# A change to a kernel

A Trainium2 kernel in Tile. Each change is traced through the code before it is run; then its result is given, and at the end why.

## The inputs

From the reference program:

~~~python
D_MODEL = 1024
BATCH = 1
SEQ = 1024
DEPTH = 1
N_MEM = 256
Q_BLOCK = 128
RMS_EPS = 1e-6
NEG_INF = -1e30
ROPE_THETA = 10000.0
POS_OFFSET_MAX = 1024
DIFF_HEADS = 8
DIFF_HALF_DIM = 32
DIFF_V_DIM = 2 * DIFF_HALF_DIM
DIFF_QK_WIDTH = DIFF_HEADS * 2 * DIFF_HALF_DIM
DIFF_WIDTH = DIFF_HEADS * DIFF_V_DIM
MLA_HEADS = 8
MLA_Q_RANK = 256
MLA_KV_RANK = 128
MLA_NOPE_DIM = 64
MLA_ROPE_DIM = 32
MLA_QK_DIM = MLA_NOPE_DIM + MLA_ROPE_DIM
MLA_V_DIM = 64
MLA_WIDTH = MLA_HEADS * MLA_V_DIM
MIX_WIDTH = DIFF_WIDTH + MLA_WIDTH
IN_SPLITS = (DIFF_QK_WIDTH,
             2 * DIFF_QK_WIDTH,
             2 * DIFF_QK_WIDTH + DIFF_WIDTH,
             2 * DIFF_QK_WIDTH + DIFF_WIDTH + MLA_Q_RANK,
             2 * DIFF_QK_WIDTH + DIFF_WIDTH + MLA_Q_RANK + MLA_KV_RANK)
IN_PROJ_WIDTH = IN_SPLITS[-1] + MLA_ROPE_DIM
MEM_HEADS = 4
MEM_HEAD_DIM = 128
MEM_WIDTH = MEM_HEADS * MEM_HEAD_DIM
N_GROUPS = 4
EXPERTS_PER_GROUP = 8
N_EXPERTS = N_GROUPS * EXPERTS_PER_GROUP
def setup_inputs(seed=0):
    out = dict(first_inputs(seed))
    for name, value in second_inputs(seed + 1).items():
        if name != "x":
            out[name + "_2"] = value
    return out
def setup_inputs(seed=0):
    import zlib
    import numpy as np
    out = dict(_drawn_inputs(seed))
    spreads = {}
    factors = {'diff_lambda_k2': 7.369,
     'norm_cross_g': 5.804,
     'norm_mem_g': 4.333,
     'b_group_router': 11.488,
     'b_expert_router': 3.342,
     'fox_q_gain_2': 7.179,
     'fox_k_gain_2': 8.0,
     'mlstm_i_bias_2': 200.0,
     'mlstm_h_gain_2': 4.057,
     'swa_q_gain_2': 8.0,
     'swa_k_gain_2': 8.0,
     'swa_sinks_2': 200.0,
     'rel_bias_2': 3.206}
    for name, (base, spread) in spreads.items():
        noise = np.random.default_rng([zlib.crc32(name.encode()), seed]).standard_normal(out[name].shape)
        drawn = base * np.exp(spread * noise) if base else spread * noise
        out[name] = jnp.asarray(drawn.astype(out[name].dtype))
    for name, factor in factors.items():
        out[name] = (out[name] * factor).astype(out[name].dtype)
    return out
~~~

## The kernel

This version passes the check below. Parts that the changes do not touch are left out, as marked.

~~~python
import math
from fractions import Fraction
from contextlib import ExitStack
import numpy as np
import concourse.bass as bass
import concourse.tile as tile
from concourse import mybir
from concourse._compat import with_exitstack
F32 = mybir.dt.float32
F32R = mybir.dt.float32r
I32 = mybir.dt.int32
U32 = mybir.dt.uint32
AF = mybir.ActivationFunctionType
OP = mybir.AluOpType
AX = mybir.AxisListType
PSUM = bass.MemoryType.PSUM
DRAM = bass.MemoryType.DRAM
P = 128
S = 1024
D = 1024
# ... lines 21 to 26 stand in the diff
PI_IN = 3.1415925
INV_FREQ = [float.fromhex(_x) for _x in (
    "0x1.0p+0", "0x1.1feb34p-1", "0x1.43d136p-2", "0x1.6c310ep-3", "0x1.99999ap-4", "0x1.ccab86p-5",
    "0x1.030dc4p-5", "0x1.235a72p-6", "0x1.47ae14p-7", "0x1.708938p-8", "0x1.9e7c6ep-9", "0x1.d22a5p-10",
    "0x1.0624dep-10", "0x1.26d42cp-11", "0x1.4b96bep-12", "0x1.74eea6p-13")]
GAINS = {}
def _gain_cols():
    col = 0
    for name, width in (
        ("norm_mix_g", 8), ("norm_cross_g", 8), ("norm_mem_g", 8), ("norm_ffn_g", 8),
        ("norm_final_g", 8), ("attn_norm_2", 8), ("ffn_norm_2", 8), ("mla_out_g", 4),
# ... lines 38 to 40 left out
    ):
        GAINS[name] = (col, width)
        col += width
    return col
NGAIN = _gain_cols()
class K:
    def __init__(self, ctx, tc, a, out):
# ... lines 48 to 50 left out
        ep = ctx.enter_context
        self.cp = ep(tc.tile_pool(name="cp", bufs=1))
        self.wp = ep(tc.tile_pool(name="wp", bufs=2))
        self.dp = ep(tc.tile_pool(name="dram", bufs=1, space=DRAM))
        self.pp = ep(tc.tile_pool(name="pp", bufs=2, space=PSUM))
    mark = staticmethod(lambda s: None)
# ... lines 57 to 59 left out
    def t(self, pool, shape, dt=F32, tag=None, bufs=None):
        return pool.tile(shape, dt, name=self.nm(tag), tag=tag, bufs=bufs)
    def ps(self, tag="mm", shape=(P, 512), bufs=None):
        return self.pp.tile(list(shape), F32, name=self.nm(tag), tag=tag, bufs=2)
    def hi(self, out, x):
        self.nc.scalar.copy(out, x)
    def lo(self, out, x, h, eng=None):
        (eng or self.nc.vector).tensor_tensor(out, x, h.bitcast(F32), op=OP.subtract)
    def load_w(self, src, kc, f):
        nc = self.nc
        out = []
        for c0 in range(0, kc, 4):
# ... lines 72 to 75 left out
            self.hi(h, raw)
            l = self.t(self.wp, [P, 4, P], F32R, tag="wlo", bufs=4)[:, :n, :f]
            self.lo(l, raw, h, nc.gpsimd)
            out += [(h[:, i], l[:, i]) for i in range(n)]
        return out
    def mm3(self, out, pairs):
        n = len(pairs)
        for i, ((lh, ll), (rh, rl)) in enumerate(pairs):
            self.nc.tensor.matmul(out, lh, rh, start=(i == 0), stop=False)
            self.nc.tensor.matmul(out, lh, rl, start=False, stop=False)
            self.nc.tensor.matmul(out, ll, rh, start=False, stop=(i == n - 1))
    def consts(self):
        nc, a, cp = self.nc, self.a, self.cp
        c = self.c = {}
        for name, shape in (("ident", [P, P]), ("ones", [P, P]), ("halves", [P, 2]), ("tri", [P, P]),
                            ("cmask", [P, P]), ("nmask", [P, P]), ("part", [P, 2]), ("stri", [P, P]), ("iota", [P, P]), ("desc", [P, 8]),
                            ("m128", [P, 7]), ("tok", [P, NB]), ("gains", [P, NGAIN])):
            c[name] = self.t(cp, shape, tag=name)
            nc.sync.dma_start(c[name], a[name])
        for name, src, m in (("identr", "ident", 1.0), ("nmaskr", "cmask", -1.0), ("nonesr", "ones", -1.0)):
            c[name] = self.t(cp, [P, P], F32R, tag=name)
            nc.vector.tensor_scalar(c[name], c[src], m, None, op0=OP.mult)
    def g(self, name, i=0):
        col, _ = GAINS[name]
        return self.c["gains"][:, col + i:col + i + 1]
    def rstd(self, pool, ss, scale, extra=1.0):
        V = self.nc.vector
        n = ss.shape[1]
        v, r, t = (self.t(pool, [P, n], tag=f"rs{x}{n}", bufs=2) for x in "vrt")
        V.tensor_scalar(v, ss, scale, EPS, op0=OP.mult, op1=OP.add)
        V.tensor_scalar(r.bitcast(I32), v.bitcast(I32), -0.5, float(0x5f3759df), op0=OP.mult, op1=OP.add)
        for e in (1.0, 1.0, extra):
            V.tensor_tensor(t, r, r, op=OP.mult)
            V.scalar_tensor_tensor(t, t, -0.5 * e, v, op0=OP.mult, op1=OP.mult)
            V.scalar_tensor_tensor(r, t, 1.5 * e, r, op0=OP.add, op1=OP.mult)
        return r
    def sums(self, sq, cols, tag):
        k = cols.shape[1]
        nb = sq.shape[1] // P
        ps = self.ps(tag)[:, :nb * k]
        for b in range(nb):
            self.nc.tensor.matmul(ps[:, b * k:(b + 1) * k], sq[:, b * P:(b + 1) * P], cols, start=(b == 0), stop=(b == nb - 1))
        return ps
    def rows(self, r, tag):
        n = r.shape[1]
        ps = self.ps(tag)[:, :n * P]
        for b in range(n):
            self.nc.tensor.transpose(ps[:, b * P:(b + 1) * P], r[:, b:b + 1].to_broadcast([P, P]), self.c["ident"])
        return ps
    def norm_part(self, pool, xs, gain, t0, w, hh, hl, half=512, sqb=3, tag="T"):
        nc = self.nc
        nch = len(xs)
        sl = slice(t0, t0 + w)
        acc = None
        for c in range(nch):
            sq = self.t(pool, [P, half], tag="sq", bufs=sqb)[:, :w]
            nc.scalar.activation(sq, xs[c][:, sl], AF.Square)
            if acc is not None:
                nc.vector.tensor_tensor(sq, sq, acc, op=OP.add)
            acc = sq
        r = self.rows(self.rstd(pool, self.sums(acc, self.c["ones"][:, 0:1], tag), 1.0 / (nch * P)), tag)
        for c in range(nch):
            if hl is None:
                nc.vector.scalar_tensor_tensor(hh[c][:, sl], xs[c][:, sl], self.g(gain, c), r, op0=OP.mult, op1=OP.mult)
                continue
            y = self.t(pool, [P, half], tag="ny", bufs=2)[:, :w]
            nc.vector.scalar_tensor_tensor(y, xs[c][:, sl], self.g(gain, c), r, op0=OP.mult, op1=OP.mult)
            self.hi(hh[c][:, sl], y)
            self.lo(hl[c][:, sl], y, hh[c][:, sl], nc.gpsimd if c % 2 else nc.vector)
    def proj_t(self, w, hh, hl, m, ntok, sink):
        kc = len(hh)
        for t0 in range(0, ntok, 512):
            n = min(512, ntok - t0)
            ps = self.ps()[:m, :n]
            self.mm3(ps, [(w[c], (hh[c][:, t0:t0 + n], hl[c][:, t0:t0 + n])) for c in range(kc)])
            sink(ps, t0, n)
# ... lines 152 to 160 left out
    def first(self):
# ... lines 162 to 168 left out
        with ExitStack() as aes:
            des = ExitStack()
            hp = des.enter_context(tc.tile_pool(name="hp", bufs=1, side="right"))
            hh, hl = ([self.t(hp, [P, S], F32R, tag=f"{n}{c}") for c in range(8)] for n in ("hh", "hl"))
            with tc.tile_pool(name="xp1", bufs=2) as xp:
                for t0 in range(0, S, 512):
                    xs = []
# ... lines 176 to 198 left out
            with tc.tile_pool(name="mlad", bufs=1, side="right") as mp:
# ... lines 200 to 220 left out
        with tc.tile_pool(name="outn", bufs=1) as np_:
# ... lines 222 to 237 left out
    def mla_norm(self, tp, mo, t0, pool=None):
# ... lines 239 to 241 left out
    def out_first(self):
        nc, tc, a = self.nc, self.tc, self.a
        with tc.tile_pool(name="mxp", bufs=1, side="right") as mp:
# ... lines 245 to 250 left out
            for c in range(8):
                nc.sync.dma_start(self.xs[c], a["xT"][c * P:(c + 1) * P, :])
                w = self.load_w(a["w_out"][0:512, c * P:(c + 1) * P], 4, P)
                def sink(ps, t0, n):
                    nc.vector.tensor_tensor(self.xs[c][:, t0:t0 + n], ps, self.xs[c][:, t0:t0 + n], op=OP.add)
# ... lines 256 to 270 left out
        ps = self.ps()[:, :2]
# ... lines 272 to 277 left out
    def latents(self, hh, hl, sp):
        nc, a = self.nc, self.a
        for f0, f in ((0, P), (P, P), (2 * P, P), (3 * P, 64)):
            w = self.load_w(a["w_lat"][:, f0:f0 + f], 8, f)
            def sink(ps, t0, n):
                y = self.t(sp, [P, 512], tag="lat", bufs=2)
                nc.scalar.copy(y[:f, :n], ps)
                nc.sync.dma_start(self.lat[f0:f0 + f, t0:t0 + n], y[:f, :n])
            self.proj_t(w, hh, hl, f, S, sink)
    def diff_proj(self, j, hh, hl, sp):
        nc, a = self.nc, self.a
        out = []
        for nmq, off in (("q", 0), ("k", 512)):
            w = self.load_w(a["w_in"][:, off + j * P:off + (j + 1) * P], 8, P)
            d = self.dp.tile([4, P, S], F32, name=self.nm("ds"))
            def sink(ps, t0, n):
                th, tl = (self.t(sp, [P, 512], F32R, tag=t, bufs=3) for t in ("qkh", "qkl"))
                if nmq == "q":
                    for h in range(2):
                        r = slice(64 * h, 64 * h + 64)
                        self.split_scaled(th[r], tl[r], ps[r], -(32 ** -0.5) * 2.0 ** (2 * j + h + 1))
                else:
                    self.hi(th, ps)
                    self.lo(tl, ps, th)
                for r, src in enumerate((th, tl, th, tl) if nmq == "q" else (th, th, tl, tl)):
                    nc.sync.dma_start(d[:, 32 * r:32 * r + 32, t0:t0 + n], src.bitcast(F32))
# ... lines 304 to 309 left out
        nc, V = self.nc, self.nc.vector
# ... lines 311 to 333 left out
                        sps = self.ps("S", (P, S), 2)
# ... lines 335 to 350 left out
        nc, a, V = self.nc, self.a, self.nc.vector
# ... lines 352 to 363 left out
        V.tensor_scalar(n, n, big, None, op0=OP.subtract)
        V.tensor_scalar(nh, n, bigger, None, op0=OP.add)
        V.tensor_scalar(nh, nh, bigger, None, op0=OP.subtract)
        V.tensor_tensor(n, n, nh, op=OP.subtract)
# ... lines 368 to 372 left out
        V.tensor_scalar(n, n, big, None, op0=OP.subtract)
# ... lines 374 to 378 left out
        V.tensor_tensor(n, n, n, op=OP.mult)
# ... lines 380 to 388 left out
                    nc.tensor.transpose(ps[:, i * P:(i + 1) * P], four[:, 4 * q + i].rearrange("p r e -> p (r e)"), self.c["ident"])
# ... lines 390 to 392 left out
    def mla_proj(self, tp):
        nc, a, V = self.nc, self.a, self.nc.vector
# ... lines 395 to 402 left out
        for t0 in range(0, S, 512):
# ... lines 404 to 408 left out
        def pair(w, sh, sl, dst, j, scale):
            th, tl = (self.t(tp, [P, S], F32R, tag=n) for n in ("mth", "mtl"))
            def sink(ps, t0, n):
                self.split_scaled(th[:, t0:t0 + n], tl[:, t0:t0 + n], ps, scale)
# ... lines 413 to 419 left out
        for tt in range(NB):
            ps = self.ps()
            sl = slice(tt * P, tt * P + P)
# ... lines 423 to 434 left out
        V.tensor_tensor(kp, kp, ks, op=OP.add)
# ... lines 436 to 440 left out
        for g in range(2):
# ... lines 442 to 445 left out
            def sink(ps, t0, n):
                z = self.t(tp, [P, 512], tag="qpz")
                V.tensor_tensor(z, ps, sin[:, t0:t0 + n], op=OP.mult)
                V.tensor_tensor(y[:, t0:t0 + n], y[:, t0:t0 + n], z, op=OP.add)
# ... lines 450 to 457 left out
        nc, c, V = self.nc, self.c, self.nc.vector
# ... lines 459 to 486 left out
    def mem_kv(self):
# ... lines 488 to 490 left out
        with tc.tile_pool(name="memp", bufs=1, side="right") as mp:
# ... lines 492 to 508 left out
            for c in range(8):
                wh, wl = self.load_wide(a["w_mem_kv"][c * P:(c + 1) * P, 512:1024])
                for i in range(2):
                    sl = slice(i * P, i * P + P)
# ... lines 513 to 516 left out
    def cross(self):
        self.mark("crossq")
        nc, tc, a, c = self.nc, self.tc, self.a, self.c
        with ExitStack() as es:
# ... lines 521 to 528 left out
            with tc.tile_pool(name="chp", bufs=1, side="right") as hp:
# ... lines 530 to 537 left out
            for t0 in range(0, S, 512):
# ... lines 539 to 541 left out
                for g in range(2):
                    pth, ptl = self.pt_chunks(sp, 8, 4)
                    for i in range(2):
                        qs = slice((2 * g + i) * P, (2 * g + i + 1) * P)
                        sps = self.ps("S", (P, S), 2)
# ... lines 547 to 552 left out
                        for h in range(4):
                            sl = slice(h * 256, (h + 1) * 256)
# ... lines 555 to 559 left out
                        o = self.ps("T")[:, :256]
# ... lines 561 to 577 left out
        nc.vector.tensor_reduce(mx, p, axis=AX.X, op=OP.max)
# ... lines 579 to 583 left out
        nc.vector.tensor_reduce(v, eq, axis=AX.X, op=OP.max)
# ... lines 585 to 589 left out
        nc.vector.tensor_reduce(mx, l, axis=AX.X, op=OP.max)
# ... lines 591 to 593 left out
        nc.vector.tensor_reduce(mx, p, axis=AX.X, op=OP.add)
# ... lines 595 to 597 left out
    def route(self, pool, rp, lg):
        nc, c = self.nc, self.c
        V = nc.vector
# ... lines 601 to 607 left out
        ep = self.softmax_small(rp, el, 8, "e")
# ... lines 609 to 613 left out
        V.tensor_tensor(den, pk[0], pk[1], op=OP.add)
        V.reciprocal(den, den)
        wt = self.t(rp, [P, NB, 2], tag="wt")
        wm = self.t(pool, [P, NB, 2], tag="wm")
        for k in range(2):
            V.tensor_tensor(wt[:, :, k:k + 1], pk[k], den, op=OP.mult)
            V.tensor_tensor(wt[:, :, k:k + 1], wt[:, :, k:k + 1], gg, op=OP.mult)
        of = [self.t(rp, [P, NB, 4, 8], tag=f"of{k}") for k in range(2)]
# ... lines 622 to 625 left out
        V.tensor_tensor(both, fl[0], fl[1], op=OP.add)
# ... lines 627 to 643 left out
        V.tensor_reduce(nv, nov, axis=AX.X, op=OP.add)
# ... lines 645 to 653 left out
        V.tensor_tensor(beg, end, nv, op=OP.subtract)
# ... lines 655 to 657 left out
        V.tensor_reduce(oe[:, 0:16], le, axis=AX.X, op=OP.add)
        V.tensor_scalar(oe[:, 0:16], oe[:, 0:16], 31.0, None, op0=OP.min)
        V.tensor_copy(oe[:, 16:17], end[:, 31:32])
        oei = self.t(pool, [P, 17], I32, tag="oei")
        V.tensor_copy(oei, oe)
        sloti = self.t(pool, [P, 2, NB], I32, tag="sloti")
# ... lines 664 to 667 left out
        for k in range(2):
            pk_, blk, pm, e, b, t = col
            V.tensor_tensor(tmp, fl[k], pos, op=OP.mult)
            V.tensor_reduce(pk_, tmp, axis=AX.X, op=OP.add)
            V.tensor_tensor(tmp, fl[k], beg[:, None, :].to_broadcast([P, NB, 32]), op=OP.mult)
            V.tensor_reduce(b, tmp, axis=AX.X, op=OP.add)
            V.tensor_tensor(ge7, pk_[:, :, None].to_broadcast([P, NB, 7]), m7[:, None, :].to_broadcast([P, NB, 7]), op=OP.is_ge)
            V.tensor_reduce(blk, ge7, axis=AX.X, op=OP.add)
# ... lines 676 to 679 left out
            V.tensor_copy(sloti[:, k], t)
# ... lines 681 to 685 left out
            for tt in range(NB):
                po = self.t(rp, [P, P], tag="po", bufs=2)
                V.tensor_scalar(po, c["iota"], pm[:, tt:tt + 1], None, op0=OP.is_equal)
                bo = self.t(rp, [P, 64], tag="bo", bufs=2)
                V.tensor_scalar(bo[:, 0:48], c["iota"][:, 0:48], b[:, tt:tt + 1], c["tok"][:, tt:tt + 1], op0=OP.is_equal, op1=OP.mult)
                V.tensor_scalar(bo[:, 48:64], c["iota"][:, 32:48], b[:, tt:tt + 1], wt[:, tt, k:k + 1], op0=OP.is_equal, op1=OP.mult)
                nc.tensor.matmul(toks, po, bo, start=(k == 0 and tt == 0), stop=(k == 1 and tt == NB - 1))
            V.tensor_scalar(t, t, -1.0, 1.0, op0=OP.mult, op1=OP.add)
            V.tensor_tensor(wm[:, :, k], wt[:, :, k], t, op=OP.mult)
        tix = self.t(pool, [P, 48], I32, tag="tix")
        V.tensor_copy(tix, toks[:, 0:48])
        ovw = self.t(pool, [P, 32], tag="ovw")
        V.tensor_copy(ovw, toks[:, 32:64])
        return sloti, wm, tix, oei, ovw
    def expert(self, ep, idx, wgu, wd, hrow):
        nc = self.nc
        xg = self.t(ep, [P, D], tag="xg", bufs=2)
        nc.gpsimd.indirect_dma_start(out=xg, out_offset=None, in_=hrow, in_offset=bass.IndirectOffsetOnAxis(ap=idx, axis=0))
        xt = self.t(ep, [P, 8, P], tag="xt", bufs=2)
        for q in range(2):
            tp = self.ps("T")
            for i in range(4):
                nc.tensor.transpose(tp[:, i * P:(i + 1) * P], xg[:, (4 * q + i) * P:(4 * q + i + 1) * P], self.c["ident"])
# ... lines 709 to 712 left out
        hid = self.t(ep, [P, 256], tag="hid", bufs=2)
        nc.scalar.activation(hid, gu[:, 0:256], AF.Silu)
        nc.vector.tensor_tensor(hid, hid, gu[:, 256:512], op=OP.mult)
        tp = self.ps("T")
        for i in range(2):
            nc.tensor.transpose(tp[:, i * P:(i + 1) * P], hid[:, i * P:(i + 1) * P], self.c["ident"])
        ht = self.t(ep, [P, 2, P], tag="ht", bufs=2)
        nc.scalar.copy(ht.rearrange("p c t -> p (c t)"), tp[:, :256])
        y = self.t(ep, [P, D], tag="y", bufs=2)
        yp = self.ps("S", (P, S), 2)
        for n in range(2):
            for c in range(2):
                nc.tensor.matmul(yp[:, n * 512:(n + 1) * 512], ht[:, c], wd[:, c, n * 512:(n + 1) * 512], start=(c == 0), stop=(c == 1))
        nc.scalar.copy(y, yp)
        return y
    def moe(self):
# ... lines 729 to 737 stand in the diff
                for t0 in range(0, S, 512):
                    self.norm_part(hp, self.xs, "norm_ffn_g", t0, 512, hf, None)
                wr = self.t(hp, [P, 8, 36], tag="wr")
                nc.sync.dma_start(wr, a["w_router"].rearrange("(c p) e -> p c e", p=P))
                br = self.t(hp, [36, 1], tag="br")
                nc.sync.dma_start(br, a["b_router"])
                lt = self.t(hp, [36, S], tag="lt")
                for t0 in range(0, S, 512):
                    ps = self.ps()[:36]
                    for i in range(8):
                        nc.tensor.matmul(ps, wr[:, i], hf[i][:, t0:t0 + 512], start=(i == 0), stop=(i == 7))
                    nc.scalar.activation(lt[:, t0:t0 + 512], ps, AF.Identity, bias=br)
                lp = self.ps()
                for tt in range(NB):
# ... lines 752 to 758 stand in the diff
                        tp = self.ps("T")
                        for i in range(4):
                            nc.tensor.transpose(tp[:, i * P:(i + 1) * P], hf[4 * q + i][:, tt * P:(tt + 1) * P], c["ident"])
                        nc.scalar.copy(row[:, q * 512:(q + 1) * 512], tp)
                    nc.sync.dma_start(hrow[tt * P:(tt + 1) * P, :], row)
            ep = es.enter_context(tc.tile_pool(name="moee", bufs=2))
            def weights(e):
                wgu = self.t(wpool, [P, 8, 512], tag="wgu", bufs=3)
                wd = self.t(wpool, [P, 2, D], tag="wd", bufs=3)
# ... lines 768 to 771 left out
            self.mark("experts")
            for e in range(32):
                wgu, wd = weights(e)
                y = self.expert(ep, tix[:, e:e + 1], wgu, wd, hrow)
                nc.sync.dma_start(yrow[e * P:(e + 1) * P, :], y)
            self.mark("overflow")
            n = nc.values_load(oei[0:1, 16:17], min_val=0, max_val=15)
            with tc.For_i(0, n, 1) as ob:
                e = nc.sync.value_load(oei[0:1, bass.ds(ob, 1)], min_val=0, max_val=31)
                wgu = self.t(wpool, [P, 8, 512], tag="wgu", bufs=3)
                wd = self.t(wpool, [P, 2, D], tag="wd", bufs=3)
                for o, name in ((0, "w_expert_gate"), (256, "w_expert_up")):
                    nc.sync.dma_start(wgu[:, :, o:o + 256], a[name][bass.ds(e, 1)].rearrange("o (c p) f -> p (o c) f", p=P))
                nc.sync.dma_start(wd, a["w_expert_down"][bass.ds(e, 1)].rearrange("o (c p) f -> p (o c) f", p=P))
                ix = self.t(ep, [P, 1], I32, tag="ovix", bufs=2)
                nc.vector.tensor_copy(ix, tix[:, bass.ds(ob + 32, 1)])
                y = self.expert(ep, ix, wgu, wd, hrow)
                ov = self.t(ep, [P, 2], tag="ov", bufs=2)
                nc.vector.tensor_copy(ov, ovw[:, bass.DynSlice(ob, 2, step=16)])
                it = self.t(ep, [P, S], tag="acc", bufs=2)
                nc.sync.dma_start(it, a["iota_s"].partition_broadcast(P))
                nc.vector.tensor_scalar(it, it, ov[:, 0:1], ov[:, 1:2], op0=OP.is_equal, op1=OP.mult)
                for i in range(8):
                    for t0 in range(0, S, 512):
# ... lines 796 to 817 stand in the diff
            for i in range(2):
                qb = 2 * g + i
                nk = (qb + 1) * P
                sps = self.ps("S", (P, S), 2)
                for k0 in range(0, nk, 512):
                    scores(sps, qb, k0, min(512, nk - k0))
                self.transp(probs(sps, qb, nk), nk, pth, ptl, i * P)
            self.pv(vs, pth, ptl, 2 * g + 2, dst[:, g * 256:(g + 1) * 256], sp)
    def pt_chunks(self, sp, nkb, bufs=3):
        n = (nkb + 3) // 4
        return tuple([self.t(sp, [P, 4, 256], F32R, tag=tag, bufs=bufs) for _ in range(n)] for tag in ("pth", "ptl"))
    def load_wide(self, src):
# ... lines 830 to 834 left out
        self.hi(h, raw)
        l = self.t(self.wp, [P, 512], F32R, tag="wlo", bufs=4)[:, :f]
        self.lo(l, raw, h, nc.gpsimd)
        return h, l
    def transp(self, p, nk, pth, ptl, off):
        nc = self.nc
        nkb = nk // P
        for k0 in range(0, nkb, 4):
            kn = min(4, nkb - k0)
            tp = self.ps("T")
            for i in range(kn):
                nc.tensor.transpose(tp[:, i * P:(i + 1) * P], p[:, (k0 + i) * P:(k0 + i + 1) * P], self.c["ident"])
            src = tp[:, :kn * P].rearrange("p (k q) -> p k q", q=P)
            h, l = (x[k0 // 4][:, :kn, off:off + P] for x in (pth, ptl))
            self.hi(h, src)
            self.lo(l, src, h)
    def pv(self, vs, pth, ptl, nkb, dst, pool):
        nc = self.nc
        o = self.ps("T")
# ... lines 854 to 861 left out
    def head_norm(self, opair, dst, gain, pool, extra, gi=0, tag="mm", tags=("hsq", 1)):
        nc = self.nc
        sq = self.t(pool, [P, S], tag=tags[0], bufs=tags[1])
        nc.scalar.activation(sq, opair, AF.Square)
        r = self.rstd(pool, self.sums(sq, self.c["halves"], tag), 1.0 / 64, extra)
        nc.vector.tensor_copy(sq.rearrange("p (b d) -> p b d", d=64), r[:, :, None].to_broadcast([P, 2 * NB, 64]))
        for t0 in range(0, S, 512):
            ps = self.ps(tag)
            for b in range(4):
                nc.tensor.transpose(ps[:, b * P:(b + 1) * P], sq[:, t0 + b * P:t0 + (b + 1) * P], self.c["ident"])
            nc.vector.scalar_tensor_tensor(dst[:, t0:t0 + 512], opair[:, t0:t0 + 512], self.g(gain, gi), ps, op0=OP.mult, op1=OP.mult)
    OFF = dict(fq=0, fk=256, fv=512, cu=772, cb=1028, cc=1284, mq=1540, mk=1796, mv=2052, mo=2316, sq=2572, sk=3084, sv=3212, gates=3340)
    def w2(self, name, j, f=P):
# ... lines 875 to 881 stand in the diff
        self.gd = self.dp.tile([4, D, S], F32, name="gd")
        self.md = self.dp.tile([2 * P, S], F32, name="mod")
        with ExitStack() as es:
            hp = es.enter_context(tc.tile_pool(name="h2p", bufs=1))
# ... lines 886 to 902 stand in the diff
                    self.gate(i, hh, hl, sp)
                self.mark("proj2")
            def three(n, j, gains, between=1):
                q = self.qk_pair(n + "q", j, hh, hl, sp, gains and gains[0], 0.125, lambda: gates(between))
                k = self.qk_pair(n + "k", j, hh, hl, sp, gains and gains[1], 1.0, lambda: gates(between))
                v = self.values(self.w2(n + "v", j), hh, hl, sp)
                gates(between)
# ... lines 910 to 913 left out
            for j in range(2):
                self.mark(f"fox{j}")
                self.fox(ap, j, d, ck)
                self.mark("proj2")
# ... lines 918 to 921 left out
            self.mark("mlstm0")
            self.mlstm(ap, 0, d, gg, cs)
            self.mark("proj2")
            d = three("m", 1, None)
            self.out_gate(1, hh, hl, sp)
            self.mark("mlstm1")
            self.mlstm(ap, 1, d, gg, cs)
            self.mark("proj2")
            kd = self.qk_pair("sk", 0, hh, hl, sp, "swa_k_gain_2", 1.0, lambda: gates(1))
            vd = self.values(self.w2("sv", 0), hh, hl, sp)
            gates(1)
            qd = [self.qk_pair("sq", 0, hh, hl, sp, "swa_q_gain_2", -0.125, lambda: gates(1))]
            sink = self.swa_sinks(ap)
            for j in range(4):
                self.mark("proj2")
                if j < 3:
                    qd.append(self.qk_pair("sq", j + 1, hh, hl, sp, "swa_q_gain_2", -0.125, lambda: gates(1)))
                self.mark(f"swa{j}")
                if j % 2 == 0:
                    ks = self.head_keys(ap, kd, j // 2)
                    vs = self.head_values(ap, vd, j // 2)
                self.swa(ap, j, qd[j], ks, vs, bd, sink)
# ... lines 944 to 949 stand in the diff
    def values(self, w, hh, hl, sp, qb=2):
        nc = self.nc
        d = self.dp.tile([P, NB, 2, P], F32, name=self.nm("vd"))
        def sink(ps, t0, n):
            vt = self.t(sp, [P, 512], tag="qkh", bufs=qb)
            nc.scalar.copy(vt, ps)
            vs = self.t(sp, [P, 4, 2, 2, 64], F32R, tag="vs", bufs=1)
            tp = self.ps()
            for i in range(4):
                nc.tensor.transpose(tp[:, i * P:(i + 1) * P], vt[:, i * P:(i + 1) * P], self.c["ident"])
            tv = tp.rearrange("p (i h d) -> p i h d", i=4, h=2)
            for h in range(2):
                dst = vs[:, :, h]
                self.hi(dst[:, :, 0], tv[:, :, h])
                self.lo(dst[:, :, 1], tv[:, :, h], dst[:, :, 0])
            nc.sync.dma_start(d[:, t0 // P:t0 // P + 4].rearrange("p t h e -> p (t h e)"), vs.rearrange("p t h a e -> p (t h a e)").bitcast(F32))
        self.proj_t(w, hh, hl, P, S, sink)
# ... lines 967 to 971 left out
    def qk_pair(self, name, j, hh, hl, sp, gain, scale, between=lambda: None):
        nc = self.nc
        f = self.t(sp, [P, S], tag="qkf", bufs=2)
        self.proj_t(self.w2(name, j), hh, hl, P, S, lambda ps, t0, n: nc.scalar.copy(f[:, t0:t0 + n], ps))
# ... lines 976 to 979 left out
        d = self.dp.tile([2, P, S], F32, name=self.nm("qkd"))
        for t0 in range(0, S, 512):
            th, tl = (self.t(sp, [P, 512], F32R, tag=t, bufs=2) for t in ("qkh", "qkl"))
            x = f[:, t0:t0 + 512]
            if scale == 1.0:
                self.hi(th, x)
                self.lo(tl, x, th)
# ... lines 987 to 1001 left out
    def row_bcast(self, dst, cols):
        nc = self.nc
        for q in range(2):
            ps = self.ps("T")
            for i in range(4):
                tt = 4 * q + i
                c = cols[:, tt] if len(cols.shape) == 3 else cols[:, tt:tt + 1].to_broadcast([P, P])
                nc.tensor.matmul(ps[:, i * P:(i + 1) * P], c, self.c["ident"], start=True, stop=True)
            nc.scalar.copy(dst[:, q * 512:(q + 1) * 512], ps)
    def small_cols(self, hh, hl, qp, sp):
        nc, a, c = self.nc, self.a, self.c
        V = nc.vector
# ... lines 1014 to 1017 left out
        self.proj_t(w, hh, hl, 12, S, lambda ps, t0, n: nc.scalar.activation(zt[:, t0:t0 + n], ps, AF.Identity, bias=bs))
        zp = self.ps()
        for tt in range(NB):
            nc.tensor.transpose(zp[:, tt * 12:tt * 12 + 12], zt[:, tt * P:(tt + 1) * P], c["ident"][0:12, 0:12])
# ... lines 1022 to 1026 left out
        V.tensor_scalar(w1, u, 2.0, None, op0=OP.add)
        V.reciprocal(w1, w1)
        V.tensor_tensor(u, u, w1, op=OP.mult)
        V.tensor_tensor(w1, u, u, op=OP.mult)
# ... lines 1031 to 1033 left out
        V.scalar_tensor_tensor(ls, e, 1.0, u, op0=OP.add, op1=OP.mult)
        V.tensor_scalar(e, z, 0.0, None, op0=OP.min)
# ... lines 1036 to 1049 left out
    def fox_decay(self, ap, sp, cs):
# ... lines 1051 to 1057 left out
        self.hi(ck, cb)
        self.lo(cl, cb, ck)
# ... lines 1060 to 1093 left out
    def out_gate(self, j, hh, hl, sp):
        nc, V = self.nc, self.nc.vector
        def sink(ps, t0, n):
            t = self.t(sp, [P, 512], tag="gate", bufs=2)
            nc.scalar.activation(t[:, :n], ps, AF.Exp, scale=-1.0)
            V.tensor_scalar(t[:, :n], t[:, :n], 1.0, None, op0=OP.add)
            V.reciprocal(t[:, :n], t[:, :n])
            nc.sync.dma_start(self.md[j * P:(j + 1) * P, t0:t0 + n], t[:, :n])
        self.proj_t(self.w2("mo", j), hh, hl, P, S, sink)
    def mlstm(self, sp, j, d, cols, cs):
        nc, c = self.nc, self.c
        V = nc.vector
# ... lines 1106 to 1141 left out
        self.head_norm(opair, opair, "mlstm_h_gain_2", sp, 1.0, gi=j, tag="T", tags=("p", 3))
        og = self.t(sp, [P, S], tag="p", bufs=3)
        nc.sync.dma_start(og, self.md[j * P:(j + 1) * P, :])
        V.tensor_tensor(opair, opair, og, op=OP.mult)
        nc.sync.dma_start(self.yd[512 + j * P:512 + (j + 1) * P, :], opair)
    def swa_bias(self, ap, sp):
        nc, a, V = self.nc, self.a, self.nc.vector
# ... lines 1149 to 1156 left out
        skew = self.dp.tile([8, P * 384], F32, name="skew")
        for h in range(8):
            ps = self.ps()[:, :384]
            nc.tensor.matmul(ps, wr[:, h], oh, start=True, stop=True)
            r = self.t(sp, [P, 512], tag="gate", bufs=2)[:, :384]
# ... lines 1162 to 1164 left out
    def swa_sinks(self, pool):
        sink1, nsink = (self.t(pool, [P, 8], tag=t, bufs=1) for t in ("sink", "nsink"))
# ... lines 1167 to 1169 left out
    def swa(self, sp, j, qd, ks, vs, bd, sinks):
        nc, c = self.nc, self.c
        V = nc.vector
        sink1, nsink = sinks
        opair = self.t(sp, [P, S], tag="opair", bufs=1)
        for h in range(2):
# ... lines 1176 to 1179 left out
            for g in range(2):
                pth, ptl = (self.t(sp, [P, 4, 256], F32R, tag=t, bufs=3).rearrange("p k (x q) -> p (k x) q", q=P) for t in ("pth", "ptl"))
                i0 = 7 * g
                sps = self.ps("S", (P, S), 2)
# ... lines 1184 to 1186 left out
                for i in range(4):
# ... lines 1188 to 1190 left out
                    o = slice(256 * (i + 1) - nk, 256 * (i + 1))
                    at.append((qb, k0 // P, o))
# ... lines 1193 to 1198 left out
                for i in range(0, 4, 2):
                    tp = self.ps("T")
                    m, first = 0, None
                    for qb, kb, o in at[i:i + 2]:
                        V.tensor_scalar(p[:, o], p[:, o], st[:, 12 + qb % 4:13 + qb % 4], None, op0=OP.mult)
                        for c0 in range(o.start, o.stop, P):
                            if first is None:
                                first = qb + kb - i0
                            nc.tensor.transpose(tp[:, m * P:(m + 1) * P], p[:, c0:c0 + P], c["ident"])
                            m += 1
                    src = tp[:, :m * P].rearrange("p (k q) -> p k q", q=P)
                    self.hi(pth[:, first:first + m], src)
                    self.lo(ptl[:, first:first + m], src, pth[:, first:first + m])
                self.band_pv(vs, pth, ptl, 4 * g, i0, opair[64 * h:64 * h + 64], sp)
        nc.sync.dma_start(self.yd[768 + j * P:768 + (j + 1) * P, :], opair)
    def band_pv(self, vs, pth, ptl, q0, i0, dst, pool):
        nc = self.nc
        o = self.ps("T")
        order = [b for b in (q0, q0 + 2, q0 - 1, q0 + 1, q0 + 3) if b >= 0]
        for i, b in enumerate(order):
            lo, hi = max(b, q0), min(b + 2, q0 + 4)
            cols, src = slice((lo - q0) * P, (hi - q0) * P), slice(lo + b - i0, hi + b - i0)
# ... lines 1221 to 1225 left out
    def conv(self, hh, hl, sp):
        nc = self.nc
        V = nc.vector
        for j in range(2):
# ... lines 1230 to 1232 left out
            self.proj_t(self.w2("cu", j), hh, hl, P, S, lambda ps, t0, n: nc.scalar.copy(z[:, 2 + t0:2 + t0 + n], ps))
            def sink(ps, t0, n):
                V.tensor_tensor(z[:, 2 + t0:2 + t0 + n], ps, z[:, 2 + t0:2 + t0 + n], op=OP.mult)
            self.proj_t(self.w2("cc", j), hh, hl, P, S, sink)
            V.tensor_scalar(y, z[:, 0:S], self.g("conv_w_2", 3 * j), None, op0=OP.mult)
            for i in (1, 2):
                V.scalar_tensor_tensor(y, z[:, i:i + S], self.g("conv_w_2", 3 * j + i), y, op0=OP.mult, op1=OP.add)
            def sink2(ps, t0, n):
# ... lines 1241 to 1254 stand in the diff
        self.x = self.t(ep(tc.tile_pool(name="xp2", bufs=1, side="right")), [P, 8, S], tag="x")
        self.xs = [self.x[:, i] for i in range(8)]
        tes, mes, yes = ExitStack(), ExitStack(), ExitStack()
        tp = tes.enter_context(tc.tile_pool(name="fft", bufs=1, side="right"))
        mp = mes.enter_context(tc.tile_pool(name="mgp", bufs=1, side="right"))
        fh = {}
        def normed(t0):
            hp = ep(tc.tile_pool(name=f"ffh{t0}", bufs=1))
            fh[t0] = [[self.t(hp, [P, 512], F32R, tag=f"{n}{i}") for i in range(8)] for n in ("hh", "hl")]
        def norm(t0):
            self.norm_part(tp, [x[:, t0:t0 + 512] for x in self.xs], "ffn_norm_2", 0, 512, *fh[t0], sqb=2)
        def gated(t0):
            hs = slice(t0, t0 + 512)
            yh, yl = ([self.t(yp, [P, 512], F32R, tag=f"{n}{i}") for i in range(10)] for n in ("yh", "yl"))
            mh, ml = ([self.t(mp, [P, 512], F32R, tag=f"{n}{i}") for i in range(8)] for n in ("mh", "ml"))
            for i in range(10):
                y = self.t(sp, [P, 512], tag="yr", bufs=2)
                nc.sync.dma_start(y, self.yd[i * P:(i + 1) * P, hs])
                self.hi(yh[i], y)
                self.lo(yl[i], y, yh[i])
            for i in range(8):
# ... lines 1276 to 1278 left out
                for b, (name, y0, n) in enumerate(branches):
                    w = self.load_w(a[name][:, i * P:(i + 1) * P], n, P)
                    ps = self.ps()
                    self.mm3(ps, [(w[c], (yh[y0 + c], yl[y0 + c])) for c in range(n)])
# ... lines 1283 to 1285 left out
                self.hi(mh[i], g[:, 0])
                self.lo(ml[i], g[:, 0], mh[i], nc.gpsimd)
            return mh, ml
        def product(t0, mh, ml):
            hs = slice(t0, t0 + 512)
            for i in range(8):
                x = self.t(mp, [P, 512], tag="xr", bufs=2)
                nc.sync.dma_start(x, self.xd[i * P:(i + 1) * P, hs])
                w = self.load_w(a["w_merge_out_2"][:, i * P:(i + 1) * P], 8, P)
                ps = self.ps()
                self.mm3(ps, [(w[c], (mh[c], ml[c])) for c in range(8)])
                nc.vector.scalar_tensor_tensor(self.xs[i][:, hs], ps, 0.5, x, op0=OP.mult, op1=OP.add)
        normed(0)
        yp = yes.enter_context(tc.tile_pool(name="myp", bufs=1))
        sp = yes.enter_context(tc.tile_pool(name="mys", bufs=1))
# ... lines 1301 to 1303 left out
        self.mark("ffnnorm")
        norm(0)
        normed(512)
        self.mark("merge")
        product(512, *m1)
        mes.close()
        self.mark("ffn")
        sp = ep(tc.tile_pool(name="ffs", bufs=2))
        first = self.ff_tiles(ep(tc.tile_pool(name="ffg0", bufs=1)), 2)
        self.ff_in(sp, 0, 2, first, fh, (0,))
        self.mark("ffnnorm")
        norm(512)
        tes.close()
        self.mark("ffn")
        self.ff_in(sp, 0, 2, first, fh, (512,))
        self.ff_out(0, 2, first)
        gp = ep(tc.tile_pool(name="ffg", bufs=1))
# ... lines 1321 to 1326 left out
    def ff_in(self, sp, f0, n, act, fh, halves):
        nc, a = self.nc, self.a
        for i in range(n):
            cols = slice((f0 + i) * P, (f0 + i + 1) * P)
            w = self.load_w(a["w_gate_2"][:, cols], 8, P)
            gs = {}
            for t0 in halves:
                gs[t0] = g = self.t(sp, [P, 512], tag="ffgate", bufs=3)
                ps = self.ps()
                self.mm3(ps, [(w[c], (fh[t0][0][c], fh[t0][1][c])) for c in range(8)])
                nc.scalar.activation(g, ps, AF.Silu)
            w = self.load_w(a["w_up_2"][:, cols], 8, P)
            for t0 in halves:
                sl = slice(t0, t0 + 512)
                g = gs[t0]
                ps = self.ps()
                self.mm3(ps, [(w[c], (fh[t0][0][c], fh[t0][1][c])) for c in range(8)])
                nc.vector.tensor_tensor(g, g, ps, op=OP.mult)
                self.hi(act[0][i][:, sl], g)
                self.lo(act[1][i][:, sl], g, act[0][i][:, sl])
    def ff_out(self, f0, n, act, out=None):
        nc = self.nc
        for i in range(8):
            w = self.load_w(self.a["w_down_2"][f0 * P:(f0 + n) * P, i * P:(i + 1) * P], n, P)
            def sink(ps, t0, m):
                sl = slice(t0, t0 + m)
                nc.vector.tensor_tensor(self.xs[i][:, sl], ps, self.xs[i][:, sl], op=OP.add)
                if out is not None:
                    nc.sync.dma_start(out[i * P:(i + 1) * P, sl], self.xs[i][:, sl])
            self.proj_t(w, *act, P, S, sink)
def layout(inp):
# ... lines 1358 to 1360 left out
    o["xT"] = ct(f["x"][0].T)
    o["memT"] = ct(f["mem"][0].T)
# ... lines 1363 to 1365 left out
    o["w_lat"] = ct(np.concatenate([lat, lat[:, 400:416], lat[:, 384:400]], axis=1))
    uq = f["w_mla_uq"][0].reshape(256, 8, 96)
    o["w_uq"] = ct(np.concatenate([uq[:, :, :64].reshape(256, 512), uq[:, :, 64:].reshape(256, 256),
                                   np.concatenate([uq[:, :, 80:], uq[:, :, 64:80]], axis=2).reshape(256, 256)], axis=1))
# ... lines 1370 to 1375 left out
    gains = np.zeros((P, NGAIN), np.float32)
# ... lines 1377 to 1413 left out
    w2 = f["w_in_2"][0]
# ... lines 1415 to 1441 left out
~~~

## The check

Each version is built for the chip and then run in the instruction-level simulator with its race detector on. The run must end, and the outputs must be finite and agree with the reference within bounds. A version can fail by a data race, a semaphore race, a deadlock, NaN or inf, wrong values, a read of memory that it has not written, or a refusal by the build. The simulator fills memory that was never written with NaN and refuses most reads of bytes that still belong to an earlier tile. Tile gives a tile its slot at its first write; tiles of one tag take their slots in the order in which the code first writes them, while other ready work may be reordered; a deadlock over slots is found when the kernel is built. The race detector takes semaphore waits and drains, with what follows from them, as order. Queue order serves between TensorE's matmuls and transposes, except in the row-tile case below; on another engine it does not order a compute instruction's write after an earlier compute instruction's read, whatever the distance. It also counts as data races, when nothing orders them, two engines on one PSUM bank and 32-partition quadrant, reads included; two matmuls from different row tiles of one tiling mode into one bank and quadrant; and two Pool instructions in which different Q7 cores both read or both write the same 16 partitions, the cores being counted from each operand's start partition. A wait on an engine's compute instruction covers its earlier compute instructions. Most reads of SBUF or PSUM bytes last written under another tensor's name are refused, padding included.

## Change 1, to the kernel above

~~~diff
--- before.py
+++ after.py
@@ -21,6 +21,7 @@
 NB = S // P
 BIG = 1e30
 EPS = 1e-6
+HALF = 6
 TWO_PI = []
 for _e in (9, 21, 33, 45):
     TWO_PI.append(math.floor((Fraction(2 * math.pi) + Fraction(2.4492935982947064e-16) - sum(map(Fraction, TWO_PI))) * 2 ** _e) / 2 ** _e)
@@ -729,9 +730,9 @@
         self.mark("moepre")
         nc, tc, a, c = self.nc, self.tc, self.a, self.c
         hrow = self.dp.tile([S, D], F32, name="hrow")
-        yrow = self.dp.tile([32 * P, D], F32, name="yrow")
+        yrow = self.yrow = self.dp.tile([32 * P, D], F32, name="yrow")
+        pool = self.xes.enter_context(tc.tile_pool(name="moep", bufs=1, side="right"))
         with ExitStack() as es:
-            pool = es.enter_context(tc.tile_pool(name="moep", bufs=1))
             wpool = es.enter_context(tc.tile_pool(name="moew", bufs=3))
             with tc.tile_pool(name="moeh", bufs=1) as hp:
                 hf = [self.t(hp, [P, S], tag=f"hf{i}") for i in range(8)]
@@ -752,7 +753,7 @@
                     nc.tensor.transpose(lp[:, tt * 36:(tt + 1) * 36], lt[:, tt * P:(tt + 1) * P], c["ident"][0:36, 0:36])
                 lg = self.t(hp, [P, NB, 36], tag="lg")
                 nc.vector.tensor_copy(lg.rearrange("p t e -> p (t e)"), lp[:, :NB * 36])
-                sloti, wt, tix, oei, ovw = self.route(pool, hp, lg)
+                *self.routes, tix, oei, ovw = self.route(pool, hp, lg)
                 for tt in range(NB):
                     row = self.t(hp, [P, D], tag="row", bufs=2)
                     for q in range(2):
@@ -796,22 +797,61 @@
                         ps = self.ps()
                         nc.tensor.matmul(ps, y[:, i * P:(i + 1) * P], it[:, t0:t0 + 512], start=True, stop=True)
                         nc.vector.tensor_tensor(self.xs[i][:, t0:t0 + 512], ps, self.xs[i][:, t0:t0 + 512], op=OP.add)
+    def combine_norm(self, tp, hh, hl):
+        nc, c, V = self.nc, self.c, self.nc.vector
+        sloti, wt = self.routes
+        g1, g2 = (c["gains"][:, GAINS[n][0]:GAINS[n][0] + 8] for n in ("norm_final_g", "attn_norm_2"))
+        g12 = self.t(tp, [P, 8], tag="g12", bufs=1)
+        V.tensor_tensor(g12, g1, g2, op=OP.mult)
+        sqg = self.t(tp, [P, 8, 2], tag="sqg", bufs=1)
+        V.memset(sqg[:, :, 0], 1.0)
+        V.tensor_tensor(sqg[:, :, 1], g1, g1, op=OP.mult)
+        first = []
+        for t0 in range(0, S, 512):
             self.mark("combine")
-            for tt in range(NB):
-                acc = self.t(ep, [P, D], tag="acc", bufs=2)
+            ss = self.ps()[:, :8]
+            for i in range(4):
+                tt = t0 // P + i
+                acc = self.t(tp, [P, D], tag="acc", bufs=2)
                 ys = []
                 for k in range(2):
-                    yg = self.t(ep, [P, D], tag="yg", bufs=4)
-                    nc.gpsimd.indirect_dma_start(out=yg, out_offset=None, in_=yrow, in_offset=bass.IndirectOffsetOnAxis(ap=sloti[:, k, tt:tt + 1], axis=0))
+                    yg = self.t(tp, [P, D], tag="yg", bufs=6)
+                    nc.gpsimd.indirect_dma_start(out=yg, out_offset=None, in_=self.yrow, in_offset=bass.IndirectOffsetOnAxis(ap=sloti[:, k, tt:tt + 1], axis=0))
                     ys.append(yg)
                 nc.scalar.activation(acc, ys[0], AF.Copy, scale=wt[:, tt, 0:1])
-                nc.vector.scalar_tensor_tensor(acc, ys[1], wt[:, tt, 1:2], acc, op0=OP.mult, op1=OP.add)
+                V.scalar_tensor_tensor(acc, ys[1], wt[:, tt, 1:2], acc, op0=OP.mult, op1=OP.add)
                 for q in range(2):
-                    tp = self.ps("T")
-                    for i in range(4):
-                        nc.tensor.transpose(tp[:, i * P:(i + 1) * P], acc[:, (4 * q + i) * P:(4 * q + i + 1) * P], c["ident"])
+                    ps = self.ps("T")
+                    for n in range(4):
+                        nc.tensor.transpose(ps[:, n * P:(n + 1) * P], acc[:, (4 * q + n) * P:(4 * q + n + 1) * P], c["ident"])
                     xv = self.x[:, 4 * q:4 * q + 4, tt * P:(tt + 1) * P]
-                    nc.vector.tensor_tensor(xv, tp.rearrange("p (c t) -> p c t", t=P), xv, op=OP.add)
+                    V.tensor_tensor(xv, ps.rearrange("p (c t) -> p c t", t=P), xv, op=OP.add)
+                sq = self.t(tp, [P, 8, P], tag="sq", bufs=2)
+                nc.scalar.activation(sq, self.x[:, :, tt * P:(tt + 1) * P], AF.Square)
+                for n in range(8):
+                    nc.tensor.matmul(ss[:, 2 * i:2 * i + 2], sq[:, n], sqg[:, n], start=(i == 0 and n == 0), stop=(i == 3 and n == 7))
+            self.mark("norm2")
+            s1, s2 = (ss.rearrange("p (b k) -> p k b", k=2)[:, k] for k in range(2))
+            r1 = self.rstd(tp, s1, 1.0 / D)
+            first.append(r1)
+            t = self.t(tp, [P, 4], tag="ssr", bufs=2)
+            V.tensor_tensor(t, s2, r1, op=OP.mult)
+            V.tensor_tensor(t, t, r1, op=OP.mult)
+            r = self.t(tp, [P, 4], tag="r12", bufs=2)
+            V.tensor_tensor(r, self.rstd(tp, t, 1.0 / D), r1, op=OP.mult)
+            r = self.rows(r, "T")
+            sl = slice(t0, t0 + 512)
+            for n in range(8):
+                y = self.t(tp, [P, 512], tag="ny", bufs=3)
+                V.scalar_tensor_tensor(y, self.xs[n][:, sl], g12[:, n:n + 1], r, op0=OP.mult, op1=OP.mult)
+                self.hi(hh[n][:, sl], y)
+                self.lo(hl[n][:, sl], y, hh[n][:, sl], nc.gpsimd if n % 2 else V)
+        for t0, r1 in zip((0, 512), first):
+            r = self.rows(r1, "T")
+            for n in range(8):
+                y = self.t(tp, [P, 512], tag="ny", bufs=3)
+                V.scalar_tensor_tensor(y, self.xs[n][:, t0:t0 + 512], self.g("norm_final_g", n), r, op0=OP.mult, op1=OP.mult)
+                nc.sync.dma_start(self.xd[n * P:(n + 1) * P, t0:t0 + 512], y)
     def attend(self, sp, scores, probs, vs, dst, bufs=3):
         for g in range(4):
             pth, ptl = self.pt_chunks(sp, 2 * g + 2, bufs)
@@ -875,7 +915,6 @@
         o = self.OFF[name] + j * P
         return self.load_w(self.a["w_in_2"][:, o:o + f], 8, f)
     def second_mix(self):
-        self.mark("norm2")
         nc, tc, a, c = self.nc, self.tc, self.a, self.c
         self.xd = self.dp.tile([D, S], F32, name="xd")
         self.yd = self.dp.tile([1280, S], F32, name="yd")
@@ -886,17 +925,16 @@
             hh = [self.t(hp, [P, S], F32R, tag=f"hh{i}") for i in range(8)]
             hl = [self.t(hp, [P, S], F32R, tag=f"hl{i}") for i in range(8)]
             with tc.tile_pool(name="h2t", bufs=2) as tp:
-                for t0 in range(0, S, 512):
-                    self.norm_part(tp, self.xs, "norm_final_g", t0, 512, self.xs, None)
-                    for i in range(8):
-                        nc.sync.dma_start(self.xd[i * P:(i + 1) * P, t0:t0 + 512], self.xs[i][:, t0:t0 + 512])
-                    self.norm_part(tp, self.xs, "attn_norm_2", t0, 512, hh, hl)
+                self.combine_norm(tp, hh, hl)
             self.xes.close()
             sp = es.enter_context(tc.tile_pool(name="d2s", bufs=1))
+            self.mark("gates")
+            for i in range(HALF):
+                self.gate(i, hh, hl, sp, (0,))
             ap = es.enter_context(tc.tile_pool(name="a2s", bufs=2))
             self.mark("proj2")
             cs, z = self.small_cols(hh, hl, ap, sp)
-            left = iter(range(32))
+            left = iter(range(HALF, 32))
             def gates(n):
                 self.mark("gates")
                 for _, i in zip(range(n), left):
@@ -944,6 +982,8 @@
             self.mark("conv")
             self.conv(hh, hl, sp)
             gates(32)
+            for i in range(HALF):
+                self.gate(i, hh, hl, sp, (512,))
             self.mark("merge")
             self.dbg("y", self.yd)
         self.merge()
@@ -1241,14 +1281,18 @@
                 V.tensor_tensor(y[:, t0:t0 + n], ps, y[:, t0:t0 + n], op=OP.mult)
             self.proj_t(self.w2("cb", j), hh, hl, P, S, sink2)
             nc.sync.dma_start(self.yd[256 + j * P:256 + (j + 1) * P, :], y)
-    def gate(self, n, hh, hl, sp):
+    def gate(self, n, hh, hl, sp, halves=(0, 512)):
         nc = self.nc
         i, b = n // 4, n % 4
         def sink(ps, t0, m):
             g = self.t(sp, [P, 512], tag="gate", bufs=2)
             nc.scalar.copy(g[:, :m], ps)
             nc.sync.dma_start(self.gd[b, i * P:(i + 1) * P, t0:t0 + m], g[:, :m])
-        self.proj_t(self.w2("gates", b * 8 + i), hh, hl, P, S, sink)
+        w = self.w2("gates", b * 8 + i)
+        for t0 in halves:
+            ps = self.ps()
+            self.mm3(ps, [(w[c], (hh[c][:, t0:t0 + 512], hl[c][:, t0:t0 + 512])) for c in range(8)])
+            sink(ps, t0, 512)
     def merge(self):
         nc, tc, a, ep = self.nc, self.tc, self.a, self.ctx.enter_context
         branches = (("w_fox_out_2", 0, 2), ("w_conv_out_2", 2, 2), ("w_mlstm_out_2", 4, 2), ("w_swa_out_2", 6, 4))
~~~

### Trace

1. The diff in order.
 - `HALF = 6` is a new constant.
 - `moe`: `yrow` is also kept as `self.yrow`; pool `moep` moves from `es` (left side) to `self.xes`, `side="right"`.
 - `route`'s results are unpacked into `self.routes` (`sloti`, `wm`) plus `tix, oei, ovw`.
 - The combine loop moves to the new `combine_norm(tp, hh, hl)`. Tags there are `g12`, `sqg`, `acc`, `yg` (6), `sq`, `rsv4`/`rsr4`/`rst4`, `ssr`, `r12`, `ny` (3). PSUM use is one "mm" bank for `ss`, and "T" banks.
 - `second_mix`: both `norm_part` calls are replaced by `combine_norm`. Gates 0..5 run the first half early and the second half at the end, and `left` starts at 6.
 - `gate` gains `halves` and runs `mm3` itself instead of `proj_t`.

2. `yrow` and `moep`. The expert loop writes `yrow[e * P:(e + 1) * P, :]` for e = 0..31, which is 4096 rows, all of the `[32 * P, D]` tile. The gather reads `self.yrow`, the same tile under the same name, so Tile sees the DMA write and the DMA read and orders them. `sloti` and `wm` live in `pool` = `moep`, which now stays open until `self.xes.close()`. That close follows `combine_norm`, so these tiles outlive their last read. The line that opens `self.xes` is left out, so the order of the right-side stack cannot be fully read.

3. Unpacking. `route` returns `sloti, wm, tix, oei, ovw`, five values. `*self.routes, tix, oei, ovw` leaves two in a list, and `sloti, wt = self.routes` matches. `wt` is `wm`, `[P, NB, 2]`, so `wt[:, tt, 0:1]` is a `[P, 1]` scale, as before.

4. Gain operands. `GAINS["norm_final_g"]` and `GAINS["attn_norm_2"]` are both 8 wide, so `g12` is `[P, 8]`. In `sqg`, `[:, n]` is `[P, 2]`: column 0 is 1.0, column 1 is g1². Both are written before the first matmul reads them.

5. Does the `ss` accumulation keep its partial sums? `start=(i == 0 and n == 0)` clears the bank's bits once. At i = 0, columns 0:2 are written by n = 0 and added to by n = 1..7. At i = 1, n = 0, columns 2:4 have clear bits, so it overwrites, then n = 1..7 add. At i = 3, n = 7, `stop` is set. The Trainium skill's PSUM page describes this idiom for groups on disjoint columns. Only one `first_mm` falls in the bank, so nothing is lost. Each matmul has lhsT `[P, P]` of squares and rhs `[P, 2]`, giving token sums on partitions; column 2i+1 holds the sum of g1²x².

6. The algebra. With r1 the rstd of x, the second norm's mean square is s2·r1²/D: `t = s2*r1*r1`, then `rstd(t)`, then times `r1`, and finally x·g1·g2·r. This agrees with the two norms in sequence. `s1, s2` are `[P, 4]` strided views of one PSUM bank, and each Vector instruction takes only one PSUM tensor input.

7. Now the slots of `rstd`. It allocates `r` by `self.t(pool, [P, n], tag=f"rs{x}{n}", bufs=2)`; with n = 4 the tag is `rsr4`, two slots. The allocations run:
 - t0 = 0: A1 = `r1`, kept by `first.append(r1)`; A2 = the second `rstd`'s result, read once into `r12`.
 - t0 = 512: A3 = `r1`, also kept; A4 = the second `rstd`'s result, read into `r12`.
 The last readers of A1 and A3 are `self.rows(r1, "T")` in the closing loop, after both halves. The question is whether two slots suffice.

8. Running it. A1 takes one slot, A2 the other. A2 is released when the product into `r12` for t0 = 0 has read it. A3 then can take A2's slot. Now A1 and A3 are both held until the closing loop. A4's first write is `V.tensor_scalar(r.bitcast(I32), ...)` in the fourth `rstd`, and it needs a third slot. None is free. Under strict rotation A3 itself would already wait on A1.

9. Could the closing loop's read of A1 be scheduled earlier and free its slot? Its data inputs are only A1 and `ident`, so by data alone it is ready early. Its output, though, is a new "T" tile from `self.ps(tag)`. Tiles of one tag are first written in code order. The code writes earlier "T" tiles first: two per `tt` for tt = 4..7, and the tile of `r = self.rows(r, "T")` for t0 = 512. That last one transposes `r12`, the product of A4 and A3.
 The chain is therefore: A4's first write needs A1 (or A3) released; release of A1 needs the closing `rows(r1, "T")`; that "T" tile must be first written after the "T" tile of `rows(r)` for t0 = 512; that tile reads `r12`; `r12` reads A4. This is a cycle.

10. Could A3 be released instead? Its readers include the closing loop's second trip, which comes later still in "T" order, so no. Could another tag have absorbed it? `r12` has its own two slots, but `first` holds the `rsr4` tiles themselves, not a copy. In the old code no `r` of `rstd` outlived its `rows` call, so two slots sufficed there. The cycle closes on every schedule.

11. Remaining places, briefly. `gather` depth: `yg` bufs 6 with two per `tt` is ample. `sq` `[P, 8, P]` has two slots and is consumed by its eight matmuls. `hh`/`hl` halves are written before the early gates read columns 0:512. Gates: 0..5 do (0,) then (512,), 6..31 do both, so `gd` is fully written before `self.merge()`. `xd` now comes from `y` tiles rather than from `xs`, and nothing reads the old in-place `xs` in the printed lines. `gate`'s `ps` is `[P, 512]` and `sink` uses m = 512, as in `proj_t`.

12. Weighing. The numerics and the accumulation bank hold. The retained `r1` tiles demand three live `rsr4` tiles from two slots, and the "T" order prevents the early read that would free one. This is certain on every schedule and is found while the kernel is built, before any value is computed. The forecast is a deadlock over slots.

Verdict before the run: it deadlocks (chance of passing: 4 in 100).

### Result

The version deadlocked.

~~~text
DeadlockException: Deadlock detected!
Tile rsr4_2897_11871 (needed by I-11874, InstTensorScalarPtr from kernel.py::107) is waiting for a slot of tag 'rsr4' of pool 'h2t' (bufs=2); all of that tag's slots are held by rsr4_2850_11650, rsr4_2892_11853.
Tile mm_2948_12078 (needed by I-12079, InstMatmult from kernel.py::85) is waiting for a slot of tag 'mm' of pool 'pp' (bufs=2); all of that tag's slots are held by mm_2932_11998, mm_2940_12038.
Tile whi_2959_12148 (needed by I-12149, InstTensorCopy from kernel.py::66) is waiting for a slot of tag 'whi' of pool 'wp' (bufs=4); all of that tag's slots are held by whi_2943_12068, whi_2946_12074, whi_2951_12108, whi_2954_12114.
Tile wraw_2969_12192 (needed by I-12193, InstDMACopy from kernel.py::75) is waiting for a slot of tag 'wraw' of pool 'wp' (bufs=3); all of that tag's slots are held by wraw_2958_12146, wraw_2961_12152, wraw_2966_12186.
If the tiles on a line above must be live at the same time, raise bufs= for their tag or give some of them another tag.
  line 1482, in kernel: with tile.TileContext(nc) as tc:
~~~

## Trying a fix

Steps 7 to 10 found this: `rsr4_2897_11871` is the fourth `rstd`'s result, and `rsr4_2850_11650` and `rsr4_2892_11853`, the two tiles kept by `first.append(r1)`, hold both slots (bufs=2) of `h2t`. The kept values need slots of their own.

~~~diff
--- before.py
+++ after.py
@@ -833,5 +833,6 @@
             self.mark("norm2")
             s1, s2 = (ss.rearrange("p (b k) -> p k b", k=2)[:, k] for k in range(2))
-            r1 = self.rstd(tp, s1, 1.0 / D)
+            r1 = self.t(tp, [P, 4], tag="r1keep", bufs=2)
+            V.tensor_copy(r1, self.rstd(tp, s1, 1.0 / D))
             first.append(r1)
             t = self.t(tp, [P, 4], tag="ssr", bufs=2)
~~~

Each first `rstd` result is now released after its copy, so the second always finds a free `rsr4` slot; the two `r1keep` slots hold exactly the two values kept for the closing loop. The `mm`, `whi` and `wraw` waits belong to later work and should clear with it. The copy adds two small tiles to `h2t`. What remains is a fault hidden behind the deadlock, since no version of this change has yet been simulated. Chance of passing: 84 in 100.

The patched version passed the check.

The run confirms that the build ends, that the outputs agree with the reference and that no fault hidden behind the deadlock shows, for the check only, since the patched version was not run on a chip. The patch cures the fault: the values kept to the closing loop no longer occupy `rsr4`. It gives up no part of the change and adds one small Vector copy per half and two small tiles. The printed code shows no other kept `rstd` result.

## Why change 1 failed

The deciding rule, that tiles of one tag are first written in the order in which the code writes them, comes from the check's text. It keeps the closing loop's `self.rows(r1, "T")` behind the "T" tile that needs the waiting `rstd`. Before the change, the printed calls of `rstd` were protected because each result is read for the last time before the next `rstd` call.

On a chip. The build stops while the instructions are being ordered, so no program exists and nothing reaches a chip.

The trace in hindsight. Steps 7 to 10 decided it. Step 10's "no `r` of `rstd` outlived its `rows` call" is loose: `head_norm` passes its `r` to `tensor_copy` and makes no `rows` call on it. Step 2 left the opening of `self.xes` unread. The patched version's run in the simulator met no fault there, nor in `sqg`, the shared `ss` bank, `yrow` or the gate halves.

To carry over. When a change keeps a helper's returned tile past a later call of that helper, count the live tiles of the helper's tag against its `bufs`. If they can exceed it, check whether the read that would free a slot must itself wait, through data or through the write order of a tag, for the tile that lacks the slot.
